# A change to a kernel

A Trainium2 kernel in raw Bass. Each change is traced through the code before it is run; then its result is given, and at the end why.

## The inputs

From the reference program:

~~~python
D_MODEL = 1024
BATCH = 1
SEQ = 256
DEPTH = 1
GRID_W = 64
CTX_LEN = 256
N_MIXERS = 2
MIXER_DELTA = 0
MIXER_HYENA = 1
N_DELTA_LAYERS = (DEPTH - MIXER_DELTA + N_MIXERS - 1) // N_MIXERS
N_HYENA_LAYERS = (DEPTH - MIXER_HYENA + N_MIXERS - 1) // N_MIXERS
EPS = 1e-6
DN_HEAD_DIM = 128
DN_HEADS = D_MODEL // DN_HEAD_DIM
DN_INNER = DN_HEADS * DN_HEAD_DIM
DN_CONV = 5
DN_CHUNK = 64
DN_CHUNK_LOG2 = 6
DN_PROJ = 4 * DN_INNER + 4 * DN_HEADS
HY_WIDTH = D_MODEL
HY_SHORT = 3
HY_BANDS = 16
HY_EMB = 1 + 2 * HY_BANDS
HY_FF = 64
HY_FAST = 0.3
HY_SLOW = 1.5
HY_TARGET = 1e-2
PEER_HEADS = 8
PEER_NKEYS = 128
PEER_EXPERTS = PEER_NKEYS * PEER_NKEYS
PEER_DK = 256
PEER_TOPK = 16
PEER_BLOCK = 128
DEPTH_2 = 2
D_MIX = D_MODEL
SSD_WIDTH = D_MIX // 2
SSD_HEAD_DIM = 64
SSD_HEADS = SSD_WIDTH // SSD_HEAD_DIM
SSD_GROUPS = 2
SSD_STATE = 64
SSD_CONV = 4
SSD_CONV_DIM = SSD_WIDTH + 2 * SSD_GROUPS * SSD_STATE
SSD_CHUNK = 128
DT_MIN = 0.001
DT_MAX = 0.1
HGRN_WIDTH = D_MIX // 4
def setup_inputs(seed=0):
    out = dict(first_inputs(seed))
    for name, value in second_inputs(seed + 1).items():
        if name != "x":
            out[name + "_2"] = value
    return out
def setup_inputs(seed=0):
    import zlib
    import numpy as np
    out = dict(_drawn_inputs(seed))
    spreads = {}
    factors = {'norm_g': 3.61,
     'dn_norm_g': 5.266,
     'norm_mix_g_2': 3.36,
     'norm_ffn_g_2': 3.298,
     'final_norm_g_2': 2.896,
     'conv_b_2': 6.155,
     'ssd_d_2': 2.807,
     'ssd_norm_g_2': 5.566,
     'hgrn_lower_bounds_2': 6.656,
     'hgrn_norm_g_2': 8.0,
     'b_grp_2': 6.705,
     'b_exp_2': 5.292}
    for name, (base, spread) in spreads.items():
        noise = np.random.default_rng([zlib.crc32(name.encode()), seed]).standard_normal(out[name].shape)
        drawn = base * np.exp(spread * noise) if base else spread * noise
        out[name] = jnp.asarray(drawn.astype(out[name].dtype))
    for name, factor in factors.items():
        out[name] = (out[name] * factor).astype(out[name].dtype)
    return out
~~~

## The kernel

This version passes the check below. Parts that the changes do not touch are left out, as marked.

~~~python
from contextlib import ExitStack
import numpy as np
import concourse.bass as bass
from concourse import mybir
F32 = mybir.dt.float32
U32 = mybir.dt.uint32
F32R = mybir.dt.float32r
ALU = mybir.AluOpType
ACT = mybir.ActivationFunctionType
AX = mybir.AxisListType.X
P = 128
T = 256
NT = T // P
D = 1024
KC = D // P
EPS = 1e-6
CW = 512
SLOT = KC * CW
NRING = 3
DN_H = 8
DN_BLOCK = 64
ROWS, ROW_W = 4, 64
# ... lines 23 to 28 stand in the diff
GATE_FLOOR = 1e-30
NGRP, EPG, NEXP, FE = 4, 8, 32, 256
LEVELS = 7
TRI = P * 3
NEG = -3.0e38
def shape_constants():
    i = np.arange(P)
    row, col = i[:, None], i[None, :]
    parts = {}
    parts["ident"] = row == col
# ... lines 39 to 77 left out
    out, at = [], {}
    n = 0
    for k, v in parts.items():
        at[k] = (n, v.shape[1])
# ... lines 82 to 85 left out
class Steps:
    def __init__(self, sem, names, base=0, done=None):
        self.sem, self.names, self.at = sem, names, {n: base + i + 1 for i, n in enumerate(names)}
# ... lines 89 to 96 left out
    def wait(self, eng, name):
        eng.wait_ge(self.sem, self.at[name])
class Chain:
    def __init__(self, eng, sem):
        self.eng, self.sem, self.n = eng, sem, 0
# ... lines 102 to 105 left out
def bc(ap, axis, n):
    v = ap.unsqueeze(axis)
    shape = list(v.shape)
    shape[axis] = n
    return v.broadcast_to(shape)
def build(nc, io):
    ctx = ExitStack()
    with ctx:
        def sb(name, shape, dt=F32):
            return ctx.enter_context(nc.sbuf_tensor(name, shape, dt))
        def sem(name):
            return ctx.enter_context(nc.semaphore(name))
        WORDS = NRING * SLOT + 32768 + 3 * P + 2 * NT * D + D + 3 * T + 256 + 1536
        slab_at = (nc.sbuf_base + 31) // 32 * 32
        ring = sb("ring", [P, WORDS])
        RB = NRING * SLOT
# ... lines 122 to 127 left out
        def r32(word, *shape):
            over.append(nc.alloc_sbuf_tensor_at(f"over{len(over)}", [P, *shape], F32R, offset=slab_at + 4 * word))
            v = over[-1][tuple(slice(None) for _ in range(len(shape) + 1))]
            return v, v.bitcast(F32)
        cst = fixed(3 * P)
        ident, ones, iota = cst[:, 0:P], cst[:, P:2 * P], cst[:, 2 * P:3 * P]
        X_at = taken[0]
        X = fixed(NT * D).rearrange("p (t d) -> p t d", t=NT)
        hT_at = taken[0]
        hT = fixed(KC * T).rearrange("p (k t) -> p k t", k=KC)
        GT_at = taken[0]
        GT = fixed(D)
        idx = fixed(3 * T).rearrange("p (a t) -> p a t", a=3)
        sm = fixed(256)
        spare_at = taken[0]
        PS = ctx.enter_context(nc.psum_tensor("PS", [P, 8, 512], F32))
        def arena(off, *shape):
            n = int(np.prod(shape))
            v = ring[:, RB + off:RB + off + n]
            if len(shape) == 1:
                return v
            names = "abcd"[:len(shape)]
            return v.rearrange(f"p ({' '.join(names)}) -> p {' '.join(names)}",
                               **{names[i]: shape[i] for i in range(1, len(shape))})
        MOD = arena(26624, 6, D)
# ... lines 153 to 164 left out
        stream = []
# ... lines 166 to 169 left out
        def ring_load(src):
            n = len(free_at)
            free_at.append(None)
            def load(sp):
# ... lines 174 to 179 left out
                sp.dma_start(dst, src).then_inc(s_ring[n % NRING], 16)
# ... lines 181 to 191 left out
        def exact3(out, lhs, rhs, start, stop):
            nc.tensor.matmul(out, lhs[0], rhs[0], start=start, stop=False)
            nc.tensor.matmul(out, lhs[0], rhs[1], start=False, stop=False)
            return nc.tensor.matmul(out, lhs[1], rhs[0], start=False, stop=stop)
        NOW, LATER = 4, 8 + 12 * LAYERS
        GRP = 4
        CHUNK = GRP * CW
        silu_c = sm[:, 184:184 + 3 * KC].rearrange("p (a k) -> p a k", a=3)
        mod_row = nc.dram_tensor("mod_row", (LATER, CW), F32).ap()
# ... lines 201 to 204 left out
        def chunk_src(w, g, k):
            return w[GRP * g:GRP * g + GRP, :, k * CW:(k + 1) * CW].rearrange("n p c -> p n c")
        def chunk_view(words):
            return words.rearrange("p (n c) -> p n c", n=GRP)
        def mod_chunk(bank, chunk, k, cond):
            for j in range(GRP):
                ins = nc.tensor.matmul(PS[32 * j:32 * j + 32, bank, :], cond, chunk[:, j, :], start=k == 0, stop=False,
                                       tile_position=(0, 32 * j))
            return ins
        def mod_bias(bank, bias):
            for j in range(GRP):
                ins = nc.tensor.matmul(PS[32 * j:32 * j + 32, bank, :], ones[0:1, 0:32], bias[:, j, :], start=False, stop=True,
                                       tile_position=(0, 32 * j))
            return ins
        def load_mod_now(sp, layer, part):
            lo, hi = ((0, 2), (2, 6))[part]
            src = mod_row[8 + 12 * layer + 2 * lo:8 + 12 * layer + 2 * hi].rearrange("n c -> (n c)").unsqueeze(0)
            sp.dma_start(MOD[:, lo:hi, :].rearrange("p a b -> p (a b)"),
                         src.broadcast_to([P, (hi - lo) * D])).then_inc(s_mod[1 + 2 * layer + part], 16)
# ... lines 224 to 226 left out
        def load_gain(g_dram):
            gain_loads.append(g_dram)
            n = len(gain_loads)
            def pool(e, c):
                e.dma_start(GT, g_dram.unsqueeze(0).broadcast_to([P, D])).then_inc(s_gain, 16)
# ... lines 232 to 311 left out
                dv_s.mark(nc.vector.scalar_tensor_tensor(A, cols[:, :, 1, :], 1.0, bc(gcol, 1, 2), ALU.add, ALU.mult), "A")
# ... lines 313 to 319 left out
                def part(k):
                    e.wait_ge(s_chunk[k], 16)
                    mod_chunk(0, chunks[k], k, rep[:, k, :])
# ... lines 323 to 354 left out
        def out_norm_stage(tag, rows, rT, first, gain, tmp, pool, mods, sc, sh, dest, A, sq, HN, split=None, logits=None, early=None):
# ... lines 356 to 650 left out
        sq = hT.rearrange("p k t -> p (k t)").rearrange("p (a c) -> p a c", a=4)
# ... lines 652 to 661 left out
        V, K = ([(w, t, b) for b in range(2) for t in range(NQ)] for w in "vk")
# ... lines 663 to 710 left out
            def row(g):
                dn2_pe.wait(e, ("c", KC * g + KC - 1))
                dn2_ac.mark(A.copy(c_row[:, g, :], PS[:, 3 + g, :]), ("row", g))
# ... lines 714 to 777 left out
            c(D_.tensor_copy(Gc, tr_bank("G")[:, 0:64].rearrange("p (t c) -> p t c", t=NQ)))
            c(D_.tensor_copy(Gtot, tr_bank("G")[:, 64:128].rearrange("p (t c) -> p t c", t=NQ)))
# ... lines 780 to 805 left out
            def sums(g):
                if g:
                    dn2_ac.wait(e, ("rt", g - 1))
                for j in range(4):
                    i = 4 * g + j
                    dn2_ac.wait(e, ("sq", i))
                    dn2_pe.mark(nc.tensor.matmul(PS[32 * j:32 * j + 32, 0, :], ones[:, 0:32], sq[:, j, :], start=True, stop=True,
                                                 tile_position=(0, 32 * j)), ("ss", i))
# ... lines 814 to 819 left out
                    dn2_pe.mark(nc.tensor.matmul(PS[:, 1 + i % 2, :], pick, rn[:, i // 4 % 2, :], start=True, stop=True), ("bc", i))
# ... lines 821 to 855 left out
                    nc.tensor.matmul(tr_bank("G")[:, o:o + 8], MASK[m], g16[:, t, d * 8:d * 8 + 8], start=True, stop=True)
                ins = nc.tensor.matmul(tr_bank("G")[:, 64 + t * 16:80 + t * 16], ones, g16[:, t, :], start=True, stop=True)
# ... lines 858 to 873 left out
        HB = DN_BLOCK
# ... lines 875 to 881 left out
        buf = []
# ... lines 883 to 1196 left out
        def dl_dve_prog(e, c):
# ... lines 1198 to 1228 left out
            def q_decay(gi):
                for d in range(2):
                    dl_ac[d].wait(e, (gi, "eG"))
                    g, tk = buf[d][f"qg{gi % 2}"], slice(tile(d, gi) * P, tile(d, gi) * P + P)
# ... lines 1233 to 1263 left out
            def update(gi):
# ... lines 1265 to 1268 left out
                for d in range(2):
                    s = state[:, d, heads(gi), :]
                    dl_pe[d].wait(e, (gi, "ds"))
                    dl_dv[d].wait(e, (gi, "sg"))
                    dl_dv[d].mark(V.tensor_tensor(s, s, wide(d, "ds"), ALU.add), (gi, "s"))
# ... lines 1274 to 1365 left out
        def pool_delta(e, c):
            blank = ring[:, spare_at + 5 * P:spare_at + 5 * P + CW]
            c(nc.gpsimd.memset(blank, 0.0))
            for home in y_homes:
                e.dma_start(home.rearrange("(p a) (b d) -> p (a b) d", p=P, d=CW),
                            blank.unsqueeze(1).broadcast_to([P, 4 * D // CW, CW])).then_inc(s_blank, 16)
            e.dma_start(mod_row[GRP:2 * GRP, :], c_row[0:P:32, 1, :]).then_inc(s_crow, 16)
            e.wait_ge(s_crow, 32)
            e.dma_start(MOD[:, 2:6, :].rearrange("p a b -> p (a b)"),
                        mod_row[0:2 * GRP].rearrange("n c -> (n c)").unsqueeze(0).broadcast_to([P, 4 * D])).then_inc(s_mod[0], 16)
            e.dma_start(ngb, io["dn_ng"].unsqueeze(0).broadcast_to([P, P])).then_inc(s_ng, 16)
# ... lines 1377 to 1379 left out
        def delta_read(sp):
            for d in range(2):
                dl_pe[d].wait(sp, dl_pe[d].names[-1])
        stream.append(delta_read)
# ... lines 1384 to 1396 stand in the diff
            def load(sp):
                for n in range(lo, hi):
                    g, k = n // KC, n % KC
                    if n >= LBUF:
                        pq_pe.wait(sp, ("l", n - LBUF))
                    sp.dma_start(l_buf[n % LBUF], chunk_src(io["mod_w"], 2 + g, k)).then_inc(s_lw[n % LBUF], 16)
                    if k == LBUF:
                        sp.dma_start(l_bias[g % 2].rearrange("p n c -> p (n c)"),
                                     io["mod_b"][8 + GRP * g:8 + GRP * g + GRP].rearrange("n c -> (n c)").unsqueeze(0)
# ... lines 1406 to 1409 left out
        stream.append(lambda sp: dno_pe.wait(sp, ("mm", 1, 1)))
# ... lines 1411 to 1413 left out
        NPH = 2 * PH
# ... lines 1415 to 1425 left out
        triple, found = arena(15360, PICKS), arena(15616, PICKS).bitcast(U32)
        third, word = [arena(12928 + i * PICKS, 2 * NT, PH // 2 * TOPK) for i in range(2)]
        shift = arena(12928 + 2 * PICKS, 2 * NT, PH // 2 * TOPK).bitcast(U32)
        three = arena(12928 + 3 * PICKS, 2, NT, PH // 2, NW)
        TS = arena(15872, NT, PH, TOPK)
        pos = arena(16128, NT, PH, TOPK)
# ... lines 1432 to 1437 stand in the diff
        score_units = [(i, t) for i, (lo, hi) in enumerate(BATCH) for t in ((None,) if hi - lo == 2 else range(NT))]
        ss_names = [("s", i, t) for i, t in score_units]
        tr_names = [("tr", a) for a in range(3)]
        L_AT, NSB = 5, 3
        l_bank = [3, 7, 6] + [4, 5, 6]
        def after_q(n):
            return [x for x in ss_names if BATCH[x[1]][1] == n] if n < NPH else []
        pq_pe = steps("pe", [x for n in range(NPH) for x in [("q", n)] + after_q(n) + ([("l", n - L_AT)] if n >= L_AT else [])] +
                      ss_names[-NT:] + [("l", m) for m in range(NPH - L_AT, NG0 * KC)] + tr_names)
# ... lines 1447 to 1456 left out
        def pool_pq(e, c):
# ... lines 1458 to 1462 left out
            for q in range(2):
                e.wait_ge(s_lrow[q], 16 * ((NG0 + 1 - q) // 2))
        def row_out(e, g):
            e.dma_start(mod_row[8 + GRP * g:8 + GRP * g + GRP, :],
                        ring[0:P:32, spare_at + g % 2 * CW:spare_at + (g % 2 + 1) * CW]).then_inc(s_lrow[g % 2], 16)
# ... lines 1468 to 1471 left out
        def pe_pq(e, c):
            def scores(names):
                e.wait_ge(s_pk, 16)
                for x in names:
# ... lines 1476 to 1480 left out
                    at = 0
# ... lines 1482 to 1487 left out
            def vectors(m):
                g, k = m // KC, m % KC
                e.wait_ge(s_lw[m % LBUF], 16 * (m // LBUF + 1))
# ... lines 1491 to 1511 left out
            pq_dv.wait(e, "sel")
# ... lines 1513 to 1517 left out
        def act_pq(e, c):
            def scores(names):
                for x in names:
                    pq_pe.wait(e, x)
                    pq_ac.mark(nc.scalar.copy(*unit_view(x[1], x[2], PS[:, 4 + ss_names.index(x) % NSB, :])), x)
            pq_ac.mark(nc.scalar.copy(GT, MOD[:, 5, :]), "gt")
            for n in range(NPH):
                pq_pe.wait(e, ("q", n))
# ... lines 1526 to 1528 left out
            for g in range(NG0):
                pq_pe.wait(e, ("l", KC * g + KC - 1))
# ... lines 1531 to 1534 left out
        def dve_pq(e, c):
# ... lines 1536 to 1579 left out
            def pick(h0):
                hs = slice(h0, h0 + HH)
                picked = partf[:, :, :, hs, :].rearrange("p a t h k -> p (a t) (h k)")
                at = [(three[:, a, t], U1h[:, t, hs, a, :]) for a in range(2) for t in range(NT)]
# ... lines 1584 to 1611 left out
            g = sel[:, 2].rearrange("p t (h k) -> p t h k", h=PH)
            for t in range(NT):
                ins = V.tensor_tensor(g[:, t], TS[:, t], TS[:, t, :, 0:1].broadcast_to([P, PH, TOPK]), ALU.subtract)
            pq_dv.mark(ins, "max")
            pq_ac.wait(e, "exp")
            g16v = sel[:, 2].rearrange("p t (h k) -> p (t h) k", h=PH)
# ... lines 1618 to 1664 stand in the diff
            equal(0)
            for n in range(NGR):
# ... lines 1667 to 1677 stand in the diff
                e.wait_ge(s_scaled_a, n + 1)
                if n >= 4:
                    e.wait_ge(s_gev, n - 3)
                for q in range(GQ):
                    ins = nc.tensor.matmul(PS[:, n % 4, q * NK:(q + 1) * NK], hot[:, n % NHOT, 0, q, :],
                                           hot[:, n % NHOT, 1, q, :], start=True, stop=True)
# ... lines 1684 to 1691 stand in the diff
                    w_pe.mark(ins, ("l", m))
            e.wait_ge(s_gmm, NGR)
            return w_pe
        def act_g(e, c):
            def scale(n):
# ... lines 1697 to 1703 stand in the diff
            for n in range(NGR):
                if n + 2 < NGR:
                    scale(n + 2)
                e.wait_ge(s_gmm, n + 1)
                nc.scalar.copy(G[:, :, n * GQ:n * GQ + GQ],
                               PS[:, n % 4, :].rearrange("p (q j) -> p j q", q=GQ)).then_inc(s_gev, 1)
                for m in w_at.get(n, ()):
# ... lines 1711 to 1867 stand in the diff
            two = final is not None and mix is not None
            A, HN = arena(12288 + D, D), arena(12288 + 4 * D, NT, D)
            ss1 = [[("ss", t, 0), ("half", t), ("ss", t, 1), ("rt", t)] for t in range(NT)]
            ss2 = [[("ss2", t), ("rt2", t)] if two else [] for t in range(NT)]
# ... lines 1872 to 1878 left out
            def cols(s):
# ... lines 1880 to 1882 left out
            def act(e, c):
                A_ = nc.scalar
                def squares(t, s):
                    dv_s.wait(e, ("x", t, s))
                    ac_s.mark(A_.activation(sq2[:, cols(s)], X[:, t, cols(s)], ACT.Square,
                                            accum_out=sm[:, 2 * t + s:2 * t + s + 1]), ("ss", t, s))
# ... lines 1889 to 1894 left out
                def second_half(t):
                    squares(t, 1)
                    ac_s.mark(A_.activation(sm[:, 8 + t:9 + t], sm[:, 2 * t + 1:2 * t + 2], ACT.Sqrt, bias=sm[:, 4 + t:5 + t],
                                            scale=1.0 / D), ("rt", t))
# ... lines 1899 to 1907 left out
                def out(t):
                    if mix is not None:
                        pe_s.wait(e, ("hT", t, 1))
# ... lines 1911 to 1920 left out
            def dve(e, c):
# ... lines 1922 to 1945 left out
                def mix_norm(t):
                    ac_s.wait(e, ("rt2" if two else "rt", t))
                    at = 12 + t if two else 8 + t
# ... lines 1949 to 1951 left out
                def out(t):
                    pe_s.wait(e, ("hT", t, 0))
# ... lines 1954 to 2015 left out
            else:
                s_out = sem("s_store")
                def sp_store(sp):
                    for t in range(NT):
                        dv_s.wait(sp, ("n", t))
                        sp.dma_start(store[t], X[:, t, :]).then_inc(s_out, 16)
                    sp.wait_ge(s_out, 16 * NT)
                stage(tag, dve=dve, act=act)
                stream.append(sp_store)
            return dv_s
        gain_mix = arena(4096, D)
        wdt_raw = ring[:, spare_at:spare_at + 64]
# ... lines 2028 to 2034 stand in the diff
        NSEG = 3
        SEG = ((0, 0), (0, 1), (1, 1))
        for layer in range(LAYERS):
            L = f"l{layer}_"
            release_ring("peer_experts" if layer == 0 else "l0_experts")
            load_wdt(layer)
            first_in = len(free_at)
            for s in (0, 1, 6, 2, 3, 5, 7):
                w = io[f"w_in{layer}"][s]
                ring_load(w if s != 3 else w.rearrange("p (k c) -> p k c", c=CW)[:, :, 0:T])
# ... lines 2045 to 2050 stand in the diff
                tail_stage("peer_out", GT, 0, final=peer_gb, mix=mix, gb_mix=gain_mix, loaded=((s_fin, 16), (s_lin[0], 32)))
            else:
                tails.append(tail_stage("l0_moe_out", None, 20480, mix=mix, gb_mix=GT, loaded=((s_next[0], 16), (s_lin[1], 16))))
            mcn = ("lev_mask", "lev_sum", "cos", "sin", "ret_decay", "inc3", "swap")
# ... lines 2055 to 2080 left out
            def proj(L=L, layer=layer, first_in=first_in):
# ... lines 2082 to 2088 left out
                s_whi, s_wuse, s_xhi, s_xlo = (sem(L + n) for n in ("whi", "wuse", "phi", "plo"))
# ... lines 2090 to 2110 left out
                def pool(e, c):
                    def load(dst, src, s):
                        e.dma_start(dst, src).then_inc(s, 16)
                    def row(a, k):
                        return a.unsqueeze(0).broadcast_to([P, k])
# ... lines 2116 to 2125 left out
                def pe(e, c):
                    keep_clock(3, 7)
                    for p, groups in enumerate(SL):
                        if p >= 2:
                            ac_s.wait(e, SL[p - 2][-1])
                        for q in range(4):
                            u = 4 * p + q
                            if p == 0:
                                e.wait_ge(s_xlo, q + 1)
                            lo_s.wait(e, u)
                            w = whi[u % 3][0], wlo[u % 3]
                            for k2 in range(2):
                                k = 2 * q + k2
                                for g in groups:
# ... lines 2140 to 2145 left out
                                    else:
                                        tk = slice(g[2] * P, (g[2] + 1) * P)
# ... lines 2148 to 2174 left out
                def out_of_psum(e, p, g):
                    A = nc.scalar
                    pe_s.wait(e, g)
                    if g[0] == "T":
                        i = g[1]
                        src = PS[:, bank(p, g):bank(p, g) + 2, 0:T]
# ... lines 2181 to 2201 left out
                def act(e, c):
                    A = nc.scalar
                    for u in range(NU):
                        if u < 4:
                            A.copy(xhi[:, 2 * u:2 * u + 2, :], hT[:, 2 * u:2 * u + 2, :]).then_inc(s_xhi, 1)
# ... lines 2207 to 2234 left out
                def dve(e, c):
# ... lines 2236 to 2249 left out
                    for u in range(NU):
                        if u < 4:
                            e.wait_ge(s_xhi, u + 1)
                            V.tensor_tensor(xlo[:, 2 * u:2 * u + 2, :], hT[:, 2 * u:2 * u + 2, :], xhi32[:, 2 * u:2 * u + 2, :],
                                            ALU.subtract).then_inc(s_xlo, 1)
# ... lines 2255 to 2364 left out
                    def sums(b):
                        for a in range(4):
                            hp, ch = a // 2, a % 2
                            lf = logf[:, ch, hp * P:(hp + 1) * P]
                            if b == 0:
                                ins = nc.tensor.matmul(PS[:, 4 + a, :], lf, lev_sum[:, 0:4, :], start=True, stop=True)
                            else:
                                ac_s.wait(e, ("ex", 0, a))
                                nc.tensor.matmul(PS[:, 4 + a, 0:3 * P], lf, lev_sum[:, 4:7, :], start=True, stop=True)
                                ins = nc.tensor.matmul(PS[:, 4 + a, 3 * P:], lf, lev_sum[:, 7 + ch, :], start=True, stop=True)
                            pe_s.mark(ins, ("sum", b, a))
# ... lines 2376 to 2633 left out
            NXR, NRAW, CHW = 3, 16, SLOT // 2
            NOWHERE = 65536.0
            STAT = 0
            NTWO, NONE, NPAIR = 3, 7, 15
# ... lines 2638 to 2756 left out
            def experts(L=L, mo_pe=mo_pe, mo_ac=mo_ac, mo_dv=mo_dv, router_logits=router_logits, s_rt=s_rt, chunk_at=chunk_at,
# ... lines 2758 to 2945 left out
                def pe(e, c):
                    T_ = nc.tensor
                    def landed(r, kind):
                        n = chunk_no[r, kind]
                        q = (n + FIRST_RAW) % NRAW
                        e.wait_ge(s_raw[q], chunk_at[n])
                        return raws[q]
                    def strips(ranks):
                        w = P // len(ranks)
                        return [(r, slice(q * w, q * w + w), (0, q * w) if q or w < P else None) for q, r in enumerate(ranks)]
                    def gate_up_part(kind, ranks, bank, x, ks=range(KC)):
                        w = {r: landed(r, kind).rearrange("p (k f) -> p k f", k=KC) for r in ranks}
                        half = slice(0, FE) if kind == "A" else slice(FE, 2 * FE)
                        for k in ks:
                            for r, cols, at in strips(ranks):
                                ins = T_.matmul(PS[cols, bank, half], x[:, k, cols], w[r][:, k, :], start=k == 0, stop=k == KC - 1,
                                                tile_position=at)
# ... lines 2963 to 2982 left out
                    def turn(i):
# ... lines 2984 to 3042 left out
                def pool(e, c):
                    def column(b, f):
                        return bass.IndirectOffsetOnAxis(ap=where[:, f * NBLK + b:f * NBLK + b + 1], axis=0)
                    def gather(i):
                        if i >= NXR:
                            mo_pe.wait(e, ("X", i - NXR))
                        e.indirect_dma_start(out=xr[i % NXR], out_offset=None, in_=x_rows, in_offset=column(blocks[i][0], 1),
                                             bounds_check=T - 1, oob_is_err=False).then_inc(s_xg[i % NXR], 16)
                    def scatter(i):
                        mo_dv.wait(e, ("y", i))
                        e.indirect_dma_start(out=y_rows, out_offset=column(blocks[i][0], 0), in_=yb[i % 2], in_offset=None,
                                             bounds_check=2 * T - 1, oob_is_err=False).then_inc(s_sc[i % 2], 16)
                    e.dma_start(x_rows.rearrange("(t p) d -> p t d", p=P), HN).then_inc(s_xrow, 16)
# ... lines 3056 to 3107 left out
def layout(i):
# ... lines 3109 to 3112 left out
    a["mod_w"] = np.concatenate([ada[4:]] + [slots(i["w_ada_2"][l]) for l in range(LAYERS)])
    a["mod_b"] = np.concatenate([i["ada_b"][0][4 * CW:]] + [i["b_ada_2"][l] for l in range(LAYERS)]).reshape(-1, CW)
# ... lines 3115 to 3118 left out
    a["dn_wba"] = np.ascontiguousarray(w[:, 4 * D:]).reshape(P, KC * 32)
    a["dn_cw"] = np.ascontiguousarray(i["dn_conv_w"][0].reshape(DN_TAPS, 24, P).transpose(2, 1, 0)).reshape(P, 24 * DN_TAPS)
    a["dn_alog"], a["dn_dt"] = i["dn_a_log"].reshape(16), i["dn_dt_bias"].reshape(16)
    a["dn_ng"] = i["dn_norm_g"][0]
# ... lines 3123 to 3130 stand in the diff
        cut = np.cumsum([512, 768, 8, 256, 256, 256, 256, 256, 256, 256, 256])[:-1]
        z, xbc, dt, hq, hf, hi, hg, rq, rk, rv, rg = np.split(w, cut, axis=1)
        def swap(m):
            return m.reshape(D, RE_H, 2, HD // 2)[:, :, ::-1].reshape(D, RE_H * HD)
        a[f"w_in{l}"] = slots(np.concatenate([xbc, hq, hf, rq, rk, swap(rq), swap(rk), hf, z, hi, hg, rv, rg], 1))
        a[f"w_dt{l}"] = np.ascontiguousarray(dt).reshape(P, KC * 8)
        a[f"ng_mix{l}"], a[f"ng_ffn{l}"] = i["norm_mix_g_2"][l], i["norm_ffn_g_2"][l]
        cw = np.concatenate([i["conv_w_2"][l], i["conv_b_2"][l][None]], 0)
        a[f"conv{l}"] = np.ascontiguousarray(cw.reshape(5, 6, P).transpose(2, 1, 0)).reshape(P, 30)
# ... lines 3140 to 3157 left out
    io = {k[3:]: nc.dram_tensor(k, v.shape, mybir.dt.from_np(v.dtype), kind="ExternalInput").ap()
          for k, v in arrays.items()}
# ... lines 3160 to 3163 left out
~~~

## The check

Each version is built for the chip and then run in the instruction-level simulator with its race detector on. The run must end, and the outputs must be finite and agree with the reference within bounds. A version can fail by a data race, a semaphore race, a deadlock, NaN or inf, wrong values, a read of memory that it has not written, or a refusal by the build. The simulator fills memory that was never written with NaN and refuses most reads of bytes that still belong to an earlier tile. The race detector takes semaphore waits and drains, with what follows from them, as order. Queue order serves between TensorE's matmuls and transposes, except in the row-tile case below; on another engine it does not order a compute instruction's write after an earlier compute instruction's read, whatever the distance. It also counts as data races, when nothing orders them, two engines on one PSUM bank and 32-partition quadrant, reads included; two matmuls from different row tiles of one tiling mode into one bank and quadrant; and two Pool instructions in which different Q7 cores both read or both write the same 16 partitions, the cores being counted from each operand's start partition. A wait on an engine's compute instruction covers its earlier compute instructions. Most reads of SBUF or PSUM bytes last written under another tensor's name are refused, padding included.

## Change 1, to the kernel above

~~~diff
--- before.py
+++ after.py
@@ -23,6 +23,8 @@
 DN_TAPS = 5
 DN_PAD = (DN_TAPS - 1) // 2
 PH, NK, TOPK = 8, 128, 16
+SP_T = 96
+DN_T = T - SP_T
 LAYERS = 2
 SSD_H, HG_H, RE_H, HD = 8, 4, 4, 64
 TAPS2 = 4
@@ -1384,13 +1386,13 @@
         first_wo = ring_loads(io["dn_wo"], 2)
         dno_pe = out_norm_stage("dn_out", gate, arena(16384, KC, T), first_wo, MOD[:, 2, :], arena(12800, CW),
                                 pool=load_gain(io["norm_g1"]), mods=0, sc=MOD[:, 4, :], sh=MOD[:, 3, :], dest=hT,
-                                A=arena(6144, D), sq=arena(7168, D), HN=arena(4096, NT, D))
+                                A=arena(6144, D), sq=arena(7168, D), HN=arena(26624, NT, D))
         first_q = len(free_at)
         NG = (LATER - 8) // GRP
         NG0 = NG // LAYERS
         LBUF = 4
         l_buf = [chunk_view(arena(18432 + q * CHUNK, CHUNK)) for q in range(LBUF)]
-        l_bias = [MOD[0:1, 2 * q:2 * q + 2, :].rearrange("p a (b c) -> p (a b) c", c=CW) for q in range(2)]
+        l_bias = [MOD[0:1, 2 * q + 2:2 * q + 4, :].rearrange("p a (b c) -> p (a b) c", c=CW) for q in range(2)]
         l_row = [ring[:, spare_at + q * CW:spare_at + (q + 1) * CW] for q in range(2)]
         s_lw, s_lb, s_lrow = [sem(f"l_w{q}") for q in range(LBUF)], [sem(f"l_bias{q}") for q in range(2)], [sem(f"l_row{q}") for q in range(2)]
         def load_l(lo, hi):
@@ -1432,6 +1434,9 @@
         part = arena(16384, 2, NT, PH, TOPK)
         partf = arena(16896, 2, NT, PH, TOPK)
         sel = arena(17408, 3, NT, PH * TOPK)
+        row_no = ring[:, spare_at + 2 * CW:spare_at + 2 * CW + P].bitcast(U32)
+        row_gate = ring[:, spare_at + 2 * CW + P:spare_at + 2 * CW + 2 * P]
+        row_hid = ring[:, spare_at + 2 * CW + 2 * P:spare_at + 2 * CW + 3 * P]
         s_pk = sem("s_pk")
         sq_names = [("q", n) for n in range(NPH)]
         BATCH = [(0, 2), (2, 4), (4, 8), (8, 12), (12, 16)]
@@ -1618,47 +1623,57 @@
             c(V.tensor_reduce(sm[:, 144:160], g16v, AX, ALU.add))
             c(V.reciprocal(sm[:, 144:160], sm[:, 144:160]))
             pq_dv.mark(V.tensor_tensor(g16v, g16v, bc(sm[:, 144:160], 2, TOPK), ALU.mult), "sel")
+            few = slice(0, SP_T)
+            c(V.scalar_tensor_tensor(row_hid[few], sel[few, 0, 0, :], float(NK), sel[few, 1, 0, :], ALU.mult, ALU.add))
+            c(V.tensor_copy(row_no[few], row_hid[few]))
+            c(V.tensor_copy(row_gate[few], sel[few, 2, 0, :]))
             for a in range(3):
                 pq_pe.wait(e, ("tr", a))
                 pq_dv.mark(V.tensor_copy(idx[:, a, :], PS[:, a, 0:T]), ("tr", a))
             return pq_dv
         stage("peer_route", pool=pool_pq, pe=pe_pq, act=act_pq, dve=dve_pq)
-        G = arena(0, NK, T)
+        G = arena(0, NK, DN_T)
         GQ = 4
         NHOT = 4
         hot = ring[:, 8192:12288].rearrange("p (b a q k) -> p b a q k", b=NHOT, a=2, q=GQ)
         s_equal, s_scaled, s_scaled_a = sem("g_equal"), sem("g_scaled"), sem("g_scaled_a")
         s_gmm, s_gev = sem("s_gmm"), sem("s_gev")
-        NGR = T // GQ
-        w_buf = [chunk_view(ring[:, 4096 + q * CHUNK:4096 + (q + 1) * CHUNK]) for q in range(2)]
-        w_bias = ring[0:1, 4096 - CHUNK:4096].rearrange("p (n c) -> p n c", n=GRP)
-        s_ww, s_wb = [sem(f"w_mod{q}") for q in range(2)], sem("w_bias")
+        NGR = DN_T // GQ
+        WBUF = 4
+        w_buf = [chunk_view(arena(at, CHUNK)) for at in (20480, 22528, 24576, 28672)]
+        w_bias = ring[0:1, RB + 30720:RB + 30720 + CHUNK].rearrange("p (n c) -> p n c", n=GRP)
+        s_wb = sem("w_bias")
+        W0 = NG0 * KC // WBUF
         w_at = {}
         for m in range(NG0 * KC):
-            w_at.setdefault(3 + (m * 5) // 2, []).append(m)
+            w_at.setdefault(1 + (m * 3) // 2, []).append(m)
         w_pe = Steps(sem("w_pe"), [("l", m) for m in range(NG0 * KC)])
         w_ac = Steps(sem("w_act"), [("row", g) for g in range(NG0)])
         def load_w(sp):
+            pq_pe.wait(sp, ("l", NG0 * KC - 1))
             for m in range(NG0 * KC):
                 g, k = m // KC, m % KC
-                if m >= 2:
-                    w_pe.wait(sp, ("l", m - 2))
-                sp.dma_start(w_buf[m % 2], chunk_src(io["mod_w"], 2 + NG0 + g, k)).then_inc(s_ww[m % 2], 16)
-                if k == 2:
+                if m >= WBUF:
+                    w_pe.wait(sp, ("l", m - WBUF))
+                sp.dma_start(w_buf[m % WBUF], chunk_src(io["mod_w"], 2 + NG0 + g, k)).then_inc(s_lw[m % WBUF], 16)
+                if k == WBUF:
                     first = 8 + GRP * (NG0 + g)
                     sp.dma_start(w_bias.rearrange("p n c -> p (n c)"),
                                  io["mod_b"][first:first + GRP].rearrange("n c -> (n c)").unsqueeze(0)).then_inc(s_wb, 16)
         stream.append(load_w)
         def act_rows(n):
             return 2 if n % 2 else 3
+        def first_token(n):
+            return SP_T + n * GQ
         def dve_g(e, c):
             def equal(n):
                 if n >= NHOT:
                     e.wait_ge(s_gmm, n - NHOT + 1)
+                t = first_token(n)
                 nc.vector.tensor_tensor(hot[:, n % NHOT], iota.unsqueeze(1).unsqueeze(1).broadcast_to([P, 2, GQ, P]),
-                                        bc(idx[:, 0:2, n * GQ:n * GQ + GQ], 3, P), ALU.is_equal).then_inc(s_equal, 1)
+                                        bc(idx[:, 0:2, t:t + GQ], 3, P), ALU.is_equal).then_inc(s_equal, 1)
             def scale(n):
-                at, t = act_rows(n), n * GQ
+                at, t = act_rows(n), first_token(n)
                 row = hot[:, n % NHOT, 1, at:GQ, :]
                 e.wait_ge(s_equal, n + 1)
                 nc.vector.tensor_tensor(row, row, bc(idx[:, 2, t + at:t + GQ], 2, P), ALU.mult).then_inc(s_scaled, 1)
@@ -1667,11 +1682,7 @@
                 if n + 1 < NGR:
                     equal(n + 1)
                 scale(n)
-            e.wait_ge(s_xhi, 1)
-            nc.vector.tensor_tensor(xs_lo, hT, xs_hi32, ALU.subtract).then_inc(s_xlo, 1)
-            peer_lo(e, 0, 0)
-            e.wait_ge(s_lo, 1)
-            e.wait_ge(s_xlo, 1)
+            e.wait_ge(s_scaled, NGR)
         def pe_g(e, c):
             for n in range(NGR):
                 e.wait_ge(s_scaled, n + 1)
@@ -1684,8 +1695,8 @@
                 ins.then_inc(s_gmm, 1)
                 for m in w_at.get(n, ()):
                     g, k = m // KC, m % KC
-                    e.wait_ge(s_ww[m % 2], 16 * (m // 2 + 1))
-                    ins = mod_chunk(l_bank[NG0 + g], w_buf[m % 2], k, silu_c[:, 2, k:k + 1].broadcast_to([P, 32]))
+                    e.wait_ge(s_lw[m % WBUF], 16 * (W0 + m // WBUF + 1))
+                    ins = mod_chunk(l_bank[NG0 + g], w_buf[m % WBUF], k, silu_c[:, 2, k:k + 1].broadcast_to([P, 32]))
                     if k == KC - 1:
                         e.wait_ge(s_wb, 16 * (g + 1))
                         ins = mod_bias(l_bank[NG0 + g], w_bias)
@@ -1697,7 +1708,8 @@
                 e.wait_ge(s_equal, n + 1)
                 for q in range(act_rows(n)):
                     row = hot[:, n % NHOT, 1, q, :]
-                    ins = nc.scalar.activation(row, row, ACT.Copy, scale=idx[:, 2, n * GQ + q:n * GQ + q + 1])
+                    t = first_token(n) + q
+                    ins = nc.scalar.activation(row, row, ACT.Copy, scale=idx[:, 2, t:t + 1])
                 ins.then_inc(s_scaled_a, 1)
             scale(0)
             scale(1)
@@ -1711,157 +1723,160 @@
                     if m % KC == KC - 1:
                         w_pe.wait(e, ("l", m))
                         w_ac.mark(row_copy(e, NG0 + m // KC), ("row", m // KC))
-                if n == NGR // 2:
-                    e.wait_ge(s_px, 16)
-                    nc.scalar.copy(xs_hi, hT).then_inc(s_xhi, 1)
-                if n == NGR - 3:
-                    w_pe.wait(e, ("l", NG0 * KC - 1))
-                    peer_hi(e, 0, 0)
             e.wait_ge(s_gev, NGR)
-            e.wait_ge(s_xhi, 1)
-            e.wait_ge(s_hi, 1)
             return w_ac
         def pool_g(e, c):
-            e.dma_start(x_home, X.rearrange("p t d -> p (t d)")).then_inc(s_px, 16)
             for g in range(NG0):
                 w_ac.wait(e, ("row", g))
                 row_out(e, NG0 + g)
             for q in range(2):
                 e.wait_ge(s_lrow[q], 8 * NG)
         stage("peer_weights", dve=dve_g, pe=pe_g, act=act_g, pool=pool_g)
-        NPART = 2 * NK
+        NHALF, NDEEP = NK // 2, 3
         PW = KC * P
-        PRAW = [ring[:, q * PW:(q + 1) * PW] for q in range(4)]
-        PSPL = [r32(4 * PW + q * 2 * PW, 2, PW) for q in range(4)]
-        xs, xs32 = r32(X_at, 2, KC, T)
-        xs_hi, xs_hi32, xs_lo = xs[:, 0], xs32[:, 0], xs[:, 1]
-        act_h = ring[:, spare_at:spare_at + 2 * T].rearrange("p (b t) -> p b t", b=2)
-        coef, coef32 = r32(spare_at + 2 * T, 2, 2, T)
-        x_home = nc.dram_tensor("x_home", (P, NT * D), F32).ap()
-        p_ld = [sem(f"p_ld{q}") for q in range(4)]
-        s_px, s_hi, s_lo, s_use = sem("p_x"), sem("p_hi"), sem("p_lo"), sem("p_use")
-        s_gelu, s_coef, s_chi, s_xhi, s_xlo = sem("p_gelu"), sem("p_coef"), sem("p_chi"), sem("p_xhi"), sem("p_xlo")
-        s_cs, s_sum, s_half = sem("p_cs"), sem("p_sum"), sem("p_half")
-        PEEL = 3
-        def pairs(e, body):
-            for m in range(PEEL):
-                body(m, 2 * m + 1, m)
-            with e.Fori(0, (NK - 1 - PEEL) // 4) as i:
-                for q in range(4):
-                    body(i * 4 + (PEEL + q), i * 8 + (2 * (PEEL + q) + 1), 4 + PEEL + q)
+        u_pair = [ring[:, 4 * PW * q:4 * PW * q + 2 * PW].rearrange("p (a k e) -> p a k e", a=2, k=KC) for q in range(NDEEP)]
+        v_pair = [ring[:, 4 * PW * q + 2 * PW:4 * PW * q + 4 * PW].rearrange("p (a d) -> p a d", a=2) for q in range(NDEEP)]
+        act_h = ring[:, spare_at:spare_at + 2 * DN_T].rearrange("p (b t) -> p b t", b=2)
+        coef = ring[:, spare_at + 2 * DN_T:spare_at + 4 * DN_T].rearrange("p (b t) -> p b t", b=2)
+        few = slice(0, SP_T)
+        x_row = arena(26624, D)[few]
+        y_row = arena(25600, D)[few]
+        NROW = 8
+        row_buf = [arena(at, D)[few] for at in (20480, 21504, 22528, 23552, 24576, 28672, 29696, 30720)]
+        y_strip = arena(31744, 2 * P)
+        u_rows, v_rows = io["peer_ur"], io["peer_v"].rearrange("a b d -> (a b) d")
+        s_raw, raw_sum = [sem(f"e_raw{q}") for q in range(16)], [0] * 16
+        s_row = [sem(f"p_row{q}") for q in range(NROW)]
+        s_up, s_down = s_raw[0:NDEEP], s_raw[NDEEP:2 * NDEEP]
+        for p in range(NHALF):
+            raw_sum[p % NDEEP] += 16
+            raw_sum[NDEEP + p % NDEEP] += 16
+        s_hid, s_gelu, s_coef, s_y = sem("p_hid"), sem("p_gelu"), sem("p_coef"), sem("p_y")
+        s_gone, s_row_gelu, s_row_coef, s_yrow = sem("p_row_gone"), sem("p_row_gelu"), sem("p_row_coef"), sem("p_y_row")
+        s_strips, s_strip_out = sem("p_strips"), sem("p_strip_out")
         def load_peer(sp):
             for n in range(first_q + 1, first_q + 4):
                 free_at[n][0].wait(sp, free_at[n][1])
-            def part(src, n, s, turn):
-                if s == 2:
-                    w_pe.wait(sp, ("l", NG0 * KC - 1))
-                if s >= 4:
-                    sp.wait_ge(s_lo, n - 3)
-                sp.dma_start(PRAW[s % 4], src).then_inc(p_ld[s % 4], 16)
-            part(io["peer_u"][0], 0, 0, 0)
-            def body(m, n, mm):
-                s = 2 * mm + 1
-                part(io["peer_u"][m + 1], n, s, 0)
-                part(io["peer_v"][:, m, :], n + 1, s + 1, 0)
-            pairs(sp, body)
-            part(io["peer_v"][:, NK - 1, :], NPART - 1, NPART - 1, 0)
+            for p in range(NHALF):
+                q = p % NDEEP
+                if p == 2:
+                    sp.wait_ge(s_gmm, NGR)
+                if p >= NDEEP:
+                    sp.wait_ge(s_hid, 2 * (p - NDEEP) + 2)
+                sp.dma_start(u_pair[q].rearrange("p a k e -> p (a k e)"), io["peer_u"][p]).then_inc(s_up[q], 16)
+                if p >= NDEEP:
+                    sp.wait_ge(s_y, 2 * (p - NDEEP) + 2)
+                sp.dma_start(v_pair[q], io["peer_v"][:, 2 * p:2 * p + 2, :]).then_inc(s_down[q], 16)
             sp.wait_ge(s_coef, 112)
             sp.dma_start(peer_gb, io["final_g"].unsqueeze(0).broadcast_to([P, D])).then_inc(s_fin, 16)
             sp.dma_start(gain_mix, io["ng_mix0"].unsqueeze(0).broadcast_to([P, D])).then_inc(s_lin[0], 16)
+            sp.wait_ge(s_gone, NK)
             load_mod_now(sp, 0, 0)
         stream.append(load_peer)
-        def ld_wait(e, n, s):
-            if isinstance(n, int):
-                e.wait_ge(p_ld[n % 4], 16 * (n // 4 + 1))
-            else:
-                e.wait_ge(p_ld[s % 4], n * 4 + (16 - 4 * (s % 4)))
         def pool_x(e, c):
-            e.wait_ge(s_use, NPART - 2)
-            e.dma_start(X.rearrange("p t d -> p (t d)"), x_home).then_inc(s_px, 16)
-            e.wait_ge(s_px, 32)
-        def peer_hi(e, n, s):
-            ld_wait(e, n, s)
-            if s >= 4:
-                e.wait_ge(s_use, n - 3)
-            nc.scalar.copy(PSPL[s % 4][0][:, 0, :], PRAW[s % 4]).then_inc(s_hi, 1)
-        def peer_lo(e, n, s):
-            e.wait_ge(s_hi, n + 1)
-            nc.vector.tensor_tensor(PSPL[s % 4][0][:, 1, :], PRAW[s % 4], PSPL[s % 4][1][:, 0, :], ALU.subtract).then_inc(s_lo, 1)
+            for r in range(2 * NK):
+                if r >= NROW:
+                    e.wait_ge(s_gone, r - NROW + 1)
+                at = r % NK
+                e.indirect_dma_start(out=row_buf[r % NROW], out_offset=None, in_=u_rows if r < NK else v_rows,
+                                     in_offset=bass.IndirectOffsetOnAxis(ap=row_no[few, at:at + 1], axis=0),
+                                     bounds_check=NK * NK - 1, oob_is_err=False).then_inc(s_row[r % NROW], 16)
+            e.wait_ge(s_gone, 2 * NK)
         def act_x(e, c):
-            def gelu(m, mm):
-                e.wait_ge(s_use, 1 if mm == 0 else m * 2)
-                if mm >= 2:
+            for m in range(NK):
+                b = m % 2
+                e.wait_ge(s_hid, m + 1)
+                if m >= 2:
                     e.wait_ge(s_coef, m - 1)
-                nc.scalar.copy(act_h[:, mm % 2, :], PS[:, mm % 2, T:2 * T]).then_inc(s_half, 1)
-                e.wait_ge(s_sum, m + 1)
-                nc.scalar.activation(act_h[:, mm % 2, :], act_h[:, mm % 2, :], ACT.Gelu).then_inc(s_gelu, 1)
-            def body(m, n, mm):
-                s = 2 * mm + 1
-                peer_hi(e, n, s)
-                peer_hi(e, n + 1, s + 1)
-                gelu(m, mm)
-            pairs(e, body)
-            peer_hi(e, NPART - 1, NPART - 1)
-            gelu(NK - 1, NK - 1)
+                nc.scalar.activation(act_h[:, b, :], PS[:, b, 0:DN_T], ACT.Gelu).then_inc(s_gelu, 1)
+                if m == NHALF:
+                    e.wait_ge(s_gone, NK)
+                    nc.scalar.activation(row_hid[few], row_hid[few], ACT.Gelu).then_inc(s_row_gelu, 1)
             e.wait_ge(s_gelu, NK)
         def dve_x(e, c):
             V = nc.vector
-            def sums(m, mm):
-                b = mm % 2
-                e.wait_ge(s_half, m + 1)
-                V.tensor_tensor(act_h[:, b, :], act_h[:, b, :], PS[:, b, 0:T], ALU.add).then_inc(s_sum, 1)
-            def coefs(m, mm):
-                b = mm % 2
+            def up_row(r):
+                buf = row_buf[r % NROW]
+                e.wait_ge(s_row[r % NROW], 16 * (r // NROW + 1))
+                V.scalar_tensor_tensor(buf, buf, 1.0, x_row, ALU.mult, ALU.mult,
+                                       accum_out=row_hid[few, r:r + 1]).then_inc(s_gone, 1)
+            def down_row(r):
+                buf, w = row_buf[r % NROW], row_hid[few, r - NK:r - NK + 1]
+                e.wait_ge(s_row[r % NROW], 16 * (r // NROW + 1))
+                if r == NK:
+                    V.tensor_scalar(y_row, buf, w, None, ALU.mult).then_inc(s_gone, 1)
+                else:
+                    e.wait_ge(s_gone, r)
+                    V.scalar_tensor_tensor(y_row, buf, w, y_row, ALU.mult, ALU.add).then_inc(s_gone, 1)
+            def row(r):
+                if r < NK:
+                    up_row(r)
+                else:
+                    down_row(r)
+            for m in range(NK):
+                b = m % 2
                 e.wait_ge(s_gelu, m + 1)
-                V.tensor_tensor(act_h[:, b, :], act_h[:, b, :], G[:, bass.ds(m, 1), :].rearrange("p a t -> p (a t)"),
-                                ALU.mult).then_inc(s_cs, 1)
-                e.wait_ge(s_cs, m + 1)
-                if mm >= 2:
-                    e.wait_ge(s_use, m * 2 - 1)
-                V.tensor_copy(coef[:, b, 0, :], act_h[:, b, :]).then_inc(s_chi, 1)
-                e.wait_ge(s_chi, m + 1)
-                V.tensor_tensor(coef[:, b, 1, :], act_h[:, b, :], coef32[:, b, 0, :], ALU.subtract).then_inc(s_coef, 1)
-            def body(m, n, mm):
-                s = 2 * mm + 1
-                peer_lo(e, n, s)
-                peer_lo(e, n + 1, s + 1)
-                sums(m, mm)
-                coefs(m, mm)
-            pairs(e, body)
-            peer_lo(e, NPART - 1, NPART - 1)
-            sums(NK - 1, NK - 1)
-            coefs(NK - 1, NK - 1)
-            e.wait_ge(s_coef, NK)
+                if m >= 2:
+                    e.wait_ge(s_y, m - 1)
+                V.tensor_tensor(coef[:, b, :], act_h[:, b, :], G[:, m, :], ALU.mult).then_inc(s_coef, 1)
+                if m == NHALF:
+                    e.wait_ge(s_row_gelu, 1)
+                    V.tensor_tensor(row_hid[few], row_hid[few], row_gate[few], ALU.mult).then_inc(s_row_coef, 1)
+                    e.wait_ge(s_row_coef, 1)
+                row(2 * m)
+                row(2 * m + 1)
+            e.wait_ge(s_strips, 1)
+            V.tensor_copy(y_strip, PS[:, 3, 0:2 * P]).then_inc(s_strip_out, 1)
+            e.wait_ge(s_gone, 2 * NK)
+            e.wait_ge(s_strip_out, 1)
         def pe_x(e, c):
-            def hid(j, n, s, jj):
-                e.wait_ge(s_lo, n + 1)
-                if jj >= 2:
-                    e.wait_ge(s_sum, j - 1)
-                w = PSPL[s % 4][0].rearrange("p h (k e) -> p h k e", k=KC)
-                both = PS[:, jj % 2, :].rearrange("p (a t) -> p a t", a=2)
-                for k in range(KC - 1):
-                    nc.tensor.matmul(both, w[:, 0, k, :], xs[:, :, k, :], start=k == 0, stop=False)
+            STRIP = 2 * P
+            def hid(m):
+                p, q = m // 2, m // 2 % NDEEP
+                e.wait_ge(s_up[q], 16 * (p // NDEEP + 1))
+                if m >= 2:
+                    e.wait_ge(s_gelu, m - 1)
                 for k in range(KC):
-                    nc.tensor.matmul(PS[:, jj % 2, 0:T], w[:, 1, k, :], xs_hi[:, k, :], start=False, stop=False)
-                nc.tensor.matmul(both, w[:, 0, KC - 1, :], xs[:, :, KC - 1, :], start=False, stop=True).then_inc(s_use, 1)
-            def y(m, n, s, mm, start=False, stop=False):
-                e.wait_ge(s_lo, n + 1)
+                    ins = nc.tensor.matmul(PS[:, m % 2, 0:DN_T], u_pair[q][:, m % 2, k, :], hT[:, k, SP_T:T],
+                                           start=k == 0, stop=k == KC - 1)
+                ins.then_inc(s_hid, 1)
+            def strips(m):
+                q = m // 2 % NDEEP
+                for j in range(4):
+                    ins = nc.tensor.matmul(PS[32 * j:32 * j + 32, 3, 0:STRIP], coef[:, m % 2, 0:32],
+                                           v_pair[q][:, m % 2, STRIP * j:STRIP * j + STRIP], start=m == 0, stop=m == NK - 1,
+                                           tile_position=(0, 32 * j))
+                return ins
+            def whole(m):
+                q = m // 2 % NDEEP
+                for h in range(2):
+                    ins = nc.tensor.matmul(PS[:, 6 + h, :], coef[:, m % 2, 32:DN_T], v_pair[q][:, m % 2, h * CW:(h + 1) * CW],
+                                           start=m == 0, stop=m == NK - 1)
+                return ins
+            def y(m):
+                p, q = m // 2, m // 2 % NDEEP
+                e.wait_ge(s_down[q], 16 * (p // NDEEP + 1))
                 e.wait_ge(s_coef, m + 1)
-                v, cf = PSPL[s % 4][0], coef[:, mm % 2]
-                for t in range(NT):
-                    for h in range(2):
-                        cols, tk = slice(h * CW, (h + 1) * CW), slice(t * P, (t + 1) * P)
-                        ins = exact3(PS[:, 4 + 2 * t + h, :], (cf[:, 0, tk], cf[:, 1, tk]), (v[:, 0, cols], v[:, 1, cols]),
-                                     start, stop)
-                ins.then_inc(s_use, 1)
-            e.wait_ge(s_xlo, 1)
-            hid(0, 0, 0, 0)
-            def body(m, n, mm):
-                hid(m + 1, n, 2 * mm + 1, mm + 1)
-                y(m, n + 1, 2 * mm + 2, mm, start=mm == 0)
-            pairs(e, body)
-            y(NK - 1, NPART - 1, NPART - 1, NK - 1, stop=True)
-            e.wait_ge(s_use, NPART)
+                if m < NK - 1:
+                    strips(m)
+                else:
+                    strips(m).then_inc(s_strips, 1)
+                whole(m).then_inc(s_y, 1)
+            hid(0)
+            for m in range(NK):
+                if m + 1 < NK:
+                    hid(m + 1)
+                y(m)
+            e.wait_ge(s_gone, 2 * NK)
+            for h in range(2):
+                nc.tensor.matmul(PS[few, 4 + h, :], ident[few, few], y_row[:, h * CW:(h + 1) * CW], start=True, stop=True)
+            e.wait_ge(s_strip_out, 1)
+            for j in range(4):
+                ins = nc.tensor.matmul(PS[SP_T:P, 4 + j // 2, j % 2 * STRIP:j % 2 * STRIP + STRIP], ident[:, 32 * j:32 * j + 32],
+                                       y_strip, start=True, stop=True, tile_position=(0, 96))
+            ins.then_inc(s_yrow, 1)
+            e.wait_ge(s_y, NK)
+            e.wait_ge(s_yrow, 1)
         stage("peer_experts", pool=pool_x, pe=pe_x, act=act_x, dve=dve_x)
         def tail_stage(tag, gain, off, final=None, mix=None, gb_mix=None, store=None, loaded=()):
             tmp, sq2 = arena(off, CW), arena(off + 2 * D, D)
@@ -2028,7 +2043,6 @@
         peer_gb = arena(D, D)
         tails = []
         s_next = [sem(f"l{layer}_next") for layer in range(LAYERS)]
-        s_raw, raw_sum = [sem(f"e_raw{q}") for q in range(16)], [0] * 16
         s_fin, s_lin = sem("s_fin"), [sem(f"l{layer}_in") for layer in range(LAYERS)]
         def load_wdt(layer):
             stream.append(lambda sp: sp.dma_start(wdt_raw, io[f"w_dt{layer}"]).then_inc(s_lin[layer], 16))
@@ -2045,6 +2059,8 @@
                 if s == 6:
                     if layer:
                         stream.append(lambda sp: tails[0].wait(sp, ("x", 1, 1)))
+                    if not layer:
+                        stream.append(lambda sp: sp.wait_ge(s_gone, 2 * NK))
                     load_mod(layer, 1)
             mix = (MOD[:, 1, :], MOD[:, 0, :], 1 + 2 * layer)
             if layer == 0:
@@ -3123,8 +3139,10 @@
     a["dn_wo"] = slots(i["dn_w_out"][0])
     a["peer_wq"] = slots(i["peer_w_q"][0])
     a["peer_kT"] = np.ascontiguousarray(i["peer_keys"][0].reshape(16, NK, P).transpose(2, 0, 1)).reshape(P, 16 * NK)
-    a["peer_u"] = np.ascontiguousarray(i["peer_u"][0].reshape(NK, NK, P, KC).transpose(1, 2, 3, 0)).reshape(NK, P, KC * P)
+    u = i["peer_u"][0].reshape(NK, NK // 2, 2, P, KC)
+    a["peer_u"] = np.ascontiguousarray(u.transpose(1, 3, 2, 4, 0)).reshape(NK // 2, P, 2 * KC * P)
     a["peer_v"] = i["peer_v"][0].reshape(NK, NK, D)
+    a["peer_ur"] = i["peer_u"][0]
     a["final_g"] = i["final_g"]
     for l in range(LAYERS):
         w = i["w_in_2"][l]
~~~

### Trace

**Step 1. Hunks in order.**
- Constants: `SP_T = 96`, `DN_T = 160`.
- `HN` of dn_out moves to arena 26624..28672 (MOD rows 0, 1). `l_bias` moves to MOD rows 2:4 and 4:6.
- New `row_no`, `row_gate`, `row_hid` at spare+1024..1408, filled in `dve_pq`.
- `G` is 128×160 = 20480 words and NGR = 40. Four `w_buf` in the arena, `w_bias` at arena 30720, `s_lw` reused, `w_at` denser, tokens offset by 96.
- Old split staging (`xs_hi`, `peer_hi`, `peer_lo`, `x_home`) removed from the g stage.
- Experts rewritten: u/v pairs in ring slots, 96 tokens by gathered rows, 160 dense; banks 0, 1, 3, 4–7; new semaphores.
- `s_raw` moves up. New wait `s_gone, 2 * NK` before `load_mod(layer, 1)`. Host layout of `peer_u`, plus `peer_ur`.

**Step 2. HN and l_bias.** `x_row = arena(26624, D)[few]` is tile 0 of HN, so it must survive two stages. Writers after dn_out: `l_bias` rows 2..5 start at 28672; `l_buf` spans 18432..26624; G ends at 20480; `w_buf` covers 20480..26624 and 28672..30720; `w_bias` covers 30720..32768. None touches 26624..27648.

Does `l_bias[1]` destroy MOD row 5 before `nc.scalar.copy(GT, MOD[:, 5, :])`? It loads at g=1, k=4, n=12, after `pq_pe.wait(sp, ("l", 8))`. With L_AT=5, ("l",8) follows ("q",13). The copy heads the ACT queue, ahead of all q evacuations. The q bank reuse waits are left out, but fourteen q results cannot fit the banks without those evacuations. `l_bias[0]` loads after ("l",0), hence after q matmuls that read hT, so MOD rows 2, 3 are spent.

**Step 3. Row numbers.** The first `c(...)` reads sel 0 and 1, already covered by the chained reduce and reciprocal. `row_gate` reads sel 2, written by the op marked "sel"; two chained instructions lie between, and a wait on an engine's compute instruction covers its earlier compute instructions. Value: idx0·128 + idx1. The dense side has idx0 on G's partition and idx1 as j, and `peer_v` is [idx0, idx1, D], so row numbers agree with `(a b)`. The spare holds 1536 words; 1408 are used, and `l_row` stops at 1024. Any other pq-stage users of spare+1024 would stand in left-out lines.

**Step 4. w chunks.** `load_w` starts after ("l",23), so all `l_buf` and `l_bias` reads are over. Each `s_lw[q]` holds 6×16 = 96 then; W0 = 24//4 = 6, so m=0 waits 112, m=4 waits 128, m=23 waits 16·(6+5+1) = 192. Six more loads per semaphore give 192. The load of m waits ("l", m-4), one in flight per semaphore. `w_bias` for g=1 loads at m=12 after ("l",8), past the bias matmul of m=7. Last slot: 1+69//2 = 35, under 40.

**Step 5. G stage.** First token 96, last group 96+156..255, in idx. G column n·4 is token 96+4n, matching `hT[:, k, SP_T:T]`. G overlaps sel, read by the DVE before `equal(0)`; evacuation follows s_gmm, which follows those reads. The removed s_xhi, s_hi, s_lo and s_px waits went with their increments; no printed line still uses them.

**Step 6. u/v loads.** Slots of 4096: p=0, 1 take ring slots 0, 1 after the free_at waits; p=2 overwrites `hot`, and `s_gmm, NGR` precedes it. p=3 (slot 0) waits s_hid≥2 for u and s_y≥2 for v; p=63 waits 122. PE's hid(6) needs u3, which needs v2 issued and hid(1): no cycle. `raw_sum` is charged 16 per load on indices 0..5; `chunk_at` lines are left out. Host transpose gives (pair, p, a, k, e) with second key 2·pair+a, equal to m.

**Step 7. Dense loop.** m=0: hid→bank 0, gelu→act_h 0, coef 0, y(0). m=2: hid waits s_gelu 1, gelu waits s_coef 1, coef waits s_y 1; each covers m-2. m=127 alike. Bank 3 strips: quadrant j accumulates tokens 96..127, columns 256j, with `start` at m==0 once per quadrant. The Trainium skill makes the zero region bank × written quadrants, so the four groups do not clear one another. `whole` fills banks 6, 7 with tokens 128..255.

**Step 8. Gathered rows.** Does Pool overwrite `w_buf` still being read? `pool_g` waited for every w_ac row, which follows the last w matmul, then for s_lrow. Gather r waits s_gone ≥ r-7, so r=8 waits row 0. The DVE waits 16·(r//8+1): 16 for r=7, 32 for r=8, 512 for r=255.

At m=64 the DVE has done 128 up rows, so ACT's `s_gone, NK` is met without needing coef 64; the DVE then waits s_row_gelu. No cycle. Down row 129 waits s_gone 129, so `y_row` is complete first. Operands start at partition 0, so no differing quadrants. Whether `accum_out` of `scalar_tensor_tensor` sums is something the Trainium skill does not say; nothing printed contradicts a sum.

**Step 9. Final assembly.** `s_strips` sits on the last strip of m=127; the DVE reads bank 3 while PE writes only 4–7. Identity matmuls put `y_row` on partitions 0..95 of banks 4, 5; strip j lands on 96..127, bank 4+j//2, half j%2. The second `start` in a bank clears bits, not data, and nothing accumulates later. Bank layout 4+2t+h holds.

**Step 10. Late DMAs.** `peer_gb` and `gain_mix` cover G of m 6..12 and 25..31, past at s_coef 112. MOD 0:2 waits s_gone 128, after the last `x_row` read. MOD 2:6 covers three of the row buffers, released by s_gone 256, and also `y_strip` at 31744, which PE reads afterwards. Does that wait cover PE? Not by itself. Ahead in the stream stand `release_ring("peer_experts")` and ring loads into all three slots, which hold v until PE's end; `pe_x` ends on s_yrow. The release body is left out. It is named by stage, and the earlier load of `wdt_raw` over `act_h` rests on it too, so its stage end comes after the y_strip reads.

**Step 11. Stage edges.** `act_h` overlaps `l_row`, read by DMA until Pool's s_lrow wait. The stage join is left out; Pool waits before leaving the stage.

**Step 12. Weighing.** No printed line yields a fault. The riskiest new access is `y_strip` under MOD's reload, closed by the release ahead of it together with `e.wait_ge(s_yrow, 1)`. Residual doubts are unseen spare users and the accumulate form. The forecast is a pass.

Verdict before the run: it passes the check (chance of passing: 80 in 100).

### Result

The version passed the check.

## Why change 1 passed

A near version deadlocked:

~~~text
DeadlockException: Deadlock detected!
simulate(): machine quiescent with 31 timeline(s) still parked — deadlock:
  Core 0: DVE waits for ACT, ACT waits for DVE.
  Core 0: DVE is stuck at I-5827 (TensorTensor, kernel.py:1825): p_row_gelu (Sem192) is 0 and must be >= 1. ACT I-2818 (Activation, kernel.py:1795) would add 1, but ACT is stuck at it.
  Core 0: ACT is stuck at I-2818 (Activation, kernel.py:1795): p_row_gone (Sem191) is 30 and must be >= 128. DVE I-5830 (TensorScalarPtr, kernel.py:1802) would add 1, but comes 2 instructions after I-5827, where DVE is stuck; 22
~~~

From that version to this one (the hunks that bear on the fault; one other is left out):

~~~diff
--- before.py
+++ after.py
@@ -1733,5 +1733,5 @@
                 e.wait_ge(s_lrow[q], 8 * NG)
         stage("peer_weights", dve=dve_g, pe=pe_g, act=act_g, pool=pool_g)
-        NPAIR, NDEEP = NK // 2, 3
+        NHALF, NDEEP = NK // 2, 3
         PW = KC * P
         u_pair = [ring[:, 4 * PW * q:4 * PW * q + 2 * PW].rearrange("p (a k e) -> p a k e", a=2, k=KC) for q in range(NDEEP)]
@@ -1759,5 +1758,5 @@
             for n in range(first_q + 1, first_q + 4):
                 free_at[n][0].wait(sp, free_at[n][1])
-            for p in range(NPAIR):
+            for p in range(NHALF):
                 q = p % NDEEP
                 if p == 2:
@@ -1791,5 +1790,5 @@
                     e.wait_ge(s_coef, m - 1)
                 nc.scalar.activation(act_h[:, b, :], PS[:, b, 0:DN_T], ACT.Gelu).then_inc(s_gelu, 1)
-                if m == NPAIR:
+                if m == NHALF:
                     e.wait_ge(s_gone, NK)
                     nc.scalar.activation(row_hid[few], row_hid[few], ACT.Gelu).then_inc(s_row_gelu, 1)
@@ -1821,5 +1820,5 @@
                     e.wait_ge(s_y, m - 1)
                 V.tensor_tensor(coef[:, b, :], act_h[:, b, :], G[:, m, :], ALU.mult).then_inc(s_coef, 1)
-                if m == NPAIR:
+                if m == NHALF:
                     e.wait_ge(s_row_gelu, 1)
                     V.tensor_tensor(row_hid[few], row_hid[few], row_gate[few], ALU.mult).then_inc(s_row_coef, 1)
~~~

The riskiest point is the handover at mid-loop: ACT takes `e.wait_ge(s_gone, NK)` and the DVE takes `e.wait_ge(s_row_gelu, 1)` before its own rows of that trip. It holds only if the DVE has already done 128 up rows, so only for m of 64 or more. `NHALF, NDEEP = NK // 2, 3` with `if m == NHALF:` gives m = 64, and 2·64 = 128 rows are done.

The near version wrote `NPAIR`, and later code in the kernel says `NTWO, NONE, NPAIR = 3, 7, 15`. The stage functions read the name when they are run, and the count in the message shows that they saw 15, so they ran after that line. At m = 15 the DVE has done rows 0..29, and the message shows p_row_gone at 30 with 128 needed; ACT waits for it while the DVE waits for p_row_gelu. The count fits 15 exactly and not 64. That late binding is Python's rule, read from the code and confirmed by the message. The range in `load_peer` would likewise have stopped at 15 pairs (not run separately). The `raw_sum` loop, as printed in change 1, runs in place before that line, so such a rebinding would not reach it. The rename removes the clash; no printed line rebinds `NHALF`. One differing hunk is left out, so what it changes cannot be read here; the count in the message is explained without it.

On a chip. No chip run of this version is shown, and a pass in the simulator leaves that open.

The trace in hindsight. Step 8 decided the handover: at m=64, 2·64 = 128 up rows are done, so `s_gone, NK` is met. It took 64 from the definition and did not ask whether the name is rebound before the stage functions run, which is the fault the near version had; the reason given was right but incomplete. The result settles, for the simulator, that `accum_out` sums, and that no unseen user of the spare words fails the check. Steps 3, 6, 10 and 11 rested on left-out lines: spare users, `chunk_at`, the release body and the stage join. Step 2 also leaned on unseen q bank waits.

To carry over. When a change adds a name in a builder whose stage functions run later, search the rest of the builder for a second assignment of that name, then recount every wait that uses it with the final value.
